# Expert FFN tail: the last quarter's finishing order, the combine's waits and PSUM banks, and an earlier start of the next layer's norm

A Trainium2 kernel in raw Bass, reviewed for correctness before it was run.

## The reference

~~~python
import math
import jax, jax.numpy as jnp
from jax import lax
import numpy as np
D_MODEL = 1024
BATCH = 1
SEQ = 512
DEPTH = 2
GRID_W = 64
CTX_LEN = 256
HEAD_DIM = 64
BLOCK = 128
EPS = 1e-6
ROPE_THETA = 10000.0
NEG_INF = -1e30
A_HEADS = 4
A_KV_HEADS = 2
WINDOW = 128
B_HEADS = 4
B_Q_RANK = 192
B_KV_RANK = 128
B_NOPE = 64
B_ROPE = 32
B_V = 64
C_HEADS = 4
C_QK = 32
C_V = 64
D_HEADS = 4
D_KV_HEADS = 2
N_EXPERTS = 16
CAPACITY_FACTOR = 2
D_EXPERT = 1024
A_COLS = A_HEADS * HEAD_DIM + 2 * A_KV_HEADS * HEAD_DIM
B_COLS = B_Q_RANK + B_KV_RANK + B_ROPE
C_COLS = 4 * C_HEADS * C_QK + C_HEADS * C_V
D_COLS = D_HEADS * HEAD_DIM + 2 * D_KV_HEADS * HEAD_DIM
IN_COLS = A_COLS + B_COLS + C_COLS + D_COLS
COL_SPLITS = (A_COLS, A_COLS + B_COLS, A_COLS + B_COLS + C_COLS)
MIX_WIDTH = A_HEADS * HEAD_DIM + B_HEADS * B_V + C_HEADS * C_V + D_HEADS * HEAD_DIM
kernel_name = "hybrid_parallel_heads_diffusion_block"
def rmsnorm(x, g):
    xf = x.astype(jnp.float32)
    y = xf * lax.rsqrt(jnp.mean(xf * xf, axis=-1, keepdims=True) + EPS)
    return (y * g.astype(jnp.float32)).astype(x.dtype)
def modulate(x, g, shift, scale):
    return rmsnorm(x, g) * (1 + scale) + shift
def adaln_params(cond, w_mod, b_mod):
    m = jax.nn.silu(cond) @ w_mod + b_mod
    return [t[..., None, :] for t in jnp.split(m, 6, axis=-1)]
def axial_rope_table(n_tokens, rot_dim):
    rows = n_tokens // GRID_W
    row = jnp.repeat(jnp.arange(rows), GRID_W)
    col = jnp.tile(jnp.arange(GRID_W), rows)
    quarter = rot_dim // 4
    inv_freq = ROPE_THETA ** (-jnp.arange(quarter, dtype=jnp.float32) / quarter)
    ang = jnp.concatenate([row[:, None] * inv_freq, col[:, None] * inv_freq], axis=-1)
    return jnp.cos(ang), jnp.sin(ang)
def apply_rope(x, table):
    cos, sin = table
    cos = cos[None, :, None, :].astype(x.dtype)
    sin = sin[None, :, None, :].astype(x.dtype)
    half = x.shape[-1] // 2
    x1, x2 = x[..., :half], x[..., half:]
    return jnp.concatenate([x1 * cos - x2 * sin, x1 * sin + x2 * cos], axis=-1)
def split_heads(t, n):
    return t.reshape(t.shape[0], t.shape[1], n, -1)
def merge_heads(t):
    return t.reshape(t.shape[0], t.shape[1], -1)
def dense_attention(q, k, v, scale, sink=None):
    b, sq, hq, dk = q.shape
    hkv = k.shape[2]
    g = hq // hkv
    nb = sq // BLOCK
    qb = q.reshape(b, nb, BLOCK, hkv, g, dk).transpose(1, 0, 2, 3, 4, 5)
    def one_block(qblk):
        s = jnp.einsum('bqhgd,bkhd->bhgqk', qblk, k).astype(jnp.float32) * scale
        if sink is not None:
            s_sink = jnp.broadcast_to(sink.astype(jnp.float32).reshape(1, hkv, g, 1, 1), s.shape[:-1] + (1,))
            p = jax.nn.softmax(jnp.concatenate([s, s_sink], axis=-1), axis=-1)[..., :-1]
        else:
            p = jax.nn.softmax(s, axis=-1)
        return jnp.einsum('bhgqk,bkhd->bqhgd', p.astype(v.dtype), v)
    o = lax.map(one_block, qb)
    return o.transpose(1, 0, 2, 3, 4, 5).reshape(b, sq, hq, v.shape[-1])
def window_attention_sink(q, k, v, k_ctx, v_ctx, sink, scale):
    b, s_len, hq, d = q.shape
    hkv = k.shape[2]
    g = hq // hkv
    nb = s_len // BLOCK
    pad = ((0, 0), (BLOCK, BLOCK), (0, 0), (0, 0))
    kp = jnp.pad(k, pad).reshape(b, nb + 2, BLOCK, hkv, d)
    vp = jnp.pad(v, pad).reshape(b, nb + 2, BLOCK, hkv, d)
    kb = jnp.concatenate([kp[:, :-2], kp[:, 1:-1], kp[:, 2:]], axis=2)
    vb = jnp.concatenate([vp[:, :-2], vp[:, 1:-1], vp[:, 2:]], axis=2)
    qb = q.reshape(b, nb, BLOCK, hkv, g, d)
    s_band = jnp.einsum('bnqhgd,bnkhd->bnhgqk', qb, kb).astype(jnp.float32) * scale
    qpos = jnp.arange(BLOCK)[:, None]
    kpos = jnp.arange(3 * BLOCK)[None, :] - BLOCK
    abs_k = (jnp.arange(nb) * BLOCK)[:, None, None] + kpos[None]
    valid = (jnp.abs(kpos - qpos) <= WINDOW)[None] & (abs_k >= 0) & (abs_k < s_len)
    s_band = jnp.where(valid[None, :, None, None], s_band, NEG_INF)
    s_ctx = jnp.einsum('bnqhgd,bkhd->bnhgqk', qb, k_ctx).astype(jnp.float32) * scale
    s_sink = jnp.broadcast_to(sink.astype(jnp.float32).reshape(1, 1, hkv, g, 1, 1), s_band.shape[:-1] + (1,))
    n_ctx = k_ctx.shape[1]
    p = jax.nn.softmax(jnp.concatenate([s_ctx, s_band, s_sink], axis=-1), axis=-1).astype(v.dtype)
    o = (jnp.einsum('bnhgqk,bkhd->bnqhgd', p[..., :n_ctx], v_ctx)
         + jnp.einsum('bnhgqk,bnkhd->bnqhgd', p[..., n_ctx:n_ctx + 3 * BLOCK], vb))
    return o.reshape(b, s_len, hq, d)
def mixer_a_qkv(p, rope):
    q, k, v = jnp.split(p, [A_HEADS * HEAD_DIM, (A_HEADS + A_KV_HEADS) * HEAD_DIM], axis=-1)
    q, k, v = split_heads(q, A_HEADS), split_heads(k, A_KV_HEADS), split_heads(v, A_KV_HEADS)
    if rope is not None:
        q, k = apply_rope(q, rope), apply_rope(k, rope)
    return q, k, v
def mixer_b_qkv(p, q_norm, w_uq, kv_norm, w_ukv, rope):
    cq, ckv, k_rope = jnp.split(p, [B_Q_RANK, B_Q_RANK + B_KV_RANK], axis=-1)
    q = split_heads(rmsnorm(cq, q_norm) @ w_uq, B_HEADS)
    kv = split_heads(rmsnorm(ckv, kv_norm) @ w_ukv, B_HEADS)
    q_nope, q_rope = q[..., :B_NOPE], q[..., B_NOPE:]
    k_nope, v = kv[..., :B_NOPE], kv[..., B_NOPE:]
    k_rope = k_rope[:, :, None, :]
    if rope is not None:
        q_rope, k_rope = apply_rope(q_rope, rope), apply_rope(k_rope, rope)
    k = jnp.concatenate([k_nope, jnp.broadcast_to(k_rope, k_nope.shape[:-1] + (B_ROPE,))], axis=-1)
    return jnp.concatenate([q_nope, q_rope], axis=-1), k, v
def mixer_c_qkv(p, rope):
    q, k, v = jnp.split(p, [2 * C_HEADS * C_QK, 4 * C_HEADS * C_QK], axis=-1)
    q, k = split_heads(q, 2 * C_HEADS), split_heads(k, 2 * C_HEADS)
    if rope is not None:
        q, k = apply_rope(q, rope), apply_rope(k, rope)
    v = jnp.repeat(split_heads(v, C_HEADS), 2, axis=2)
    return q, k, v
def diff_combine(o, lam_params, subln, layer):
    b, s_len = o.shape[:2]
    o = o.reshape(b, s_len, C_HEADS, 2, C_V)
    lam_init = 0.8 - 0.6 * math.exp(-0.3 * layer)
    lp = lam_params.astype(jnp.float32)
    lam = jnp.exp(jnp.sum(lp[0] * lp[1])) - jnp.exp(jnp.sum(lp[2] * lp[3])) + lam_init
    out = o[:, :, :, 0] - lam.astype(o.dtype) * o[:, :, :, 1]
    return merge_heads(rmsnorm(out, subln) * (1 - lam_init))
def mixer_d_qkv(p, q_norm, k_norm, rope):
    q, k, v = jnp.split(p, [D_HEADS * HEAD_DIM, (D_HEADS + D_KV_HEADS) * HEAD_DIM], axis=-1)
    q = rmsnorm(split_heads(q, D_HEADS), q_norm)
    k = rmsnorm(split_heads(k, D_KV_HEADS), k_norm)
    v = split_heads(v, D_KV_HEADS)
    if rope is not None:
        q, k = apply_rope(q, rope), apply_rope(k, rope)
    return q, k, v
def token_mixers(hl, hc, layer, with_ctx_out, w_in, a_sink, b_q_norm, b_w_uq, b_kv_norm, b_w_ukv,
                 c_lambda, c_subln, d_q_norm, d_k_norm, w_out, rope64, rope32):
    pa, pb, pc, pd = jnp.split(hl @ w_in, COL_SPLITS, axis=-1)
    ca, cb, cc, cd = jnp.split(hc @ w_in, COL_SPLITS, axis=-1)
    qa, ka, va = mixer_a_qkv(pa, rope64)
    qac, kac, vac = mixer_a_qkv(ca, None)
    qb, kb, vb = mixer_b_qkv(pb, b_q_norm, b_w_uq, b_kv_norm, b_w_ukv, rope32)
    qbc, kbc, vbc = mixer_b_qkv(cb, b_q_norm, b_w_uq, b_kv_norm, b_w_ukv, None)
    qc, kc, vc = mixer_c_qkv(pc, rope32)
    qcc, kcc, vcc = mixer_c_qkv(cc, None)
    qd, kd, vd = mixer_d_qkv(pd, d_q_norm, d_k_norm, rope64)
    qdc, kdc, vdc = mixer_d_qkv(cd, d_q_norm, d_k_norm, None)
    scale64 = HEAD_DIM ** -0.5
    scale_b = (B_NOPE + B_ROPE) ** -0.5
    scale_c = C_QK ** -0.5
    cat = lambda t_ctx, t_lat: jnp.concatenate([t_ctx, t_lat], axis=1)
    oa = window_attention_sink(qa, ka, va, kac, vac, a_sink, scale64)
    ob = dense_attention(qb, cat(kbc, kb), cat(vbc, vb), scale_b)
    oc = diff_combine(dense_attention(qc, cat(kcc, kc), cat(vcc, vc), scale_c), c_lambda, c_subln, layer)
    od = dense_attention(qd, cat(kdc, kd), cat(vdc, vd), scale64)
    out_lat = jnp.concatenate([merge_heads(oa), merge_heads(ob), oc, merge_heads(od)], axis=-1) @ w_out
    if not with_ctx_out:
        return out_lat, None
    oac = dense_attention(qac, kac, vac, scale64, sink=a_sink)
    obc = dense_attention(qbc, kbc, vbc, scale_b)
    occ = diff_combine(dense_attention(qcc, kcc, vcc, scale_c), c_lambda, c_subln, layer)
    odc = dense_attention(qdc, kdc, vdc, scale64)
    out_ctx = jnp.concatenate([merge_heads(oac), merge_heads(obc), occ, merge_heads(odc)], axis=-1) @ w_out
    return out_lat, out_ctx
def expert_choice_ffn(h, w_router, w_gate, w_up, w_down):
    b, n, d = h.shape
    cap = CAPACITY_FACTOR * n // N_EXPERTS
    logits = jnp.einsum('bnd,de->ben', h, w_router).astype(jnp.float32)
    affinity = jax.nn.softmax(logits, axis=1)
    gates, idx = lax.top_k(affinity, cap)
    xs = jax.vmap(lambda hb, ib: hb[ib])(h, idx)
    a = jnp.einsum('becd,edf->becf', xs, w_gate)
    u = jnp.einsum('becd,edf->becf', xs, w_up)
    y = jnp.einsum('becf,efd->becd', jax.nn.silu(a) * u, w_down) * gates[..., None].astype(h.dtype)
    return jax.vmap(lambda yb, ib: jnp.zeros((n, d), yb.dtype).at[ib.reshape(-1)].add(yb.reshape(-1, d)))(y, idx)
def setup_inputs(seed: int = 0) -> dict:
    key = jax.random.key(seed)
    ks = jax.random.split(key, 24)
    D, L = D_MODEL, DEPTH
    def nrm(i, shape, s):
        return jax.random.normal(ks[i], shape, jnp.float32) * s
    def gain(i, shape):
        return 1.0 + nrm(i, shape, 0.02)
    return {
        "x": nrm(0, (BATCH, SEQ, D), 1.0),
        "c": nrm(1, (BATCH, D), 1.0),
        "ctx": nrm(2, (BATCH, CTX_LEN, D), 1.0),
        "c_ctx": nrm(3, (D,), 1.0),
        "w_mod": nrm(4, (L, D, 6 * D), 0.5 * D ** -0.5),
        "b_mod": nrm(5, (L, 6 * D), 0.02),
        "g_attn": gain(6, (L, D)),
        "g_ffn": gain(7, (L, D)),
        "w_in": nrm(8, (L, D, IN_COLS), D ** -0.5),
        "a_sink": nrm(9, (L, A_HEADS), 0.5),
        "b_q_norm": gain(10, (L, B_Q_RANK)),
        "b_w_uq": nrm(11, (L, B_Q_RANK, B_HEADS * (B_NOPE + B_ROPE)), B_Q_RANK ** -0.5),
        "b_kv_norm": gain(12, (L, B_KV_RANK)),
        "b_w_ukv": nrm(13, (L, B_KV_RANK, B_HEADS * (B_NOPE + B_V)), B_KV_RANK ** -0.5),
        "c_lambda": nrm(14, (L, 4, C_QK), 0.1),
        "c_subln": gain(15, (L, C_V)),
        "d_q_norm": gain(16, (L, HEAD_DIM)),
        "d_k_norm": gain(17, (L, HEAD_DIM)),
        "w_out": nrm(18, (L, MIX_WIDTH, D), MIX_WIDTH ** -0.5),
        "w_router": nrm(19, (L, D, N_EXPERTS), D ** -0.5),
        "w_gate": nrm(20, (L, N_EXPERTS, D, D_EXPERT), D ** -0.5),
        "w_up": nrm(21, (L, N_EXPERTS, D, D_EXPERT), D ** -0.5),
        "w_down": nrm(22, (L, N_EXPERTS, D_EXPERT, D), D_EXPERT ** -0.5),
        "g_final": gain(23, (D,)),
    }
def reference(x, c, ctx, c_ctx, w_mod, b_mod, g_attn, g_ffn, w_in, a_sink, b_q_norm, b_w_uq,
              b_kv_norm, b_w_ukv, c_lambda, c_subln, d_q_norm, d_k_norm, w_out, w_router,
              w_gate, w_up, w_down, g_final):
    n_tokens = x.shape[1]
    rope64 = axial_rope_table(n_tokens, HEAD_DIM)
    rope32 = axial_rope_table(n_tokens, C_QK)
    xl, xc = x, ctx
    for l in range(DEPTH):
        last = l == DEPTH - 1
        sh_a, sc_a, gt_a, sh_f, sc_f, gt_f = adaln_params(c, w_mod[l], b_mod[l])
        csh_a, csc_a, cgt_a, csh_f, csc_f, cgt_f = adaln_params(c_ctx, w_mod[l], b_mod[l])
        hl = modulate(xl, g_attn[l], sh_a, sc_a)
        hc = modulate(xc, g_attn[l], csh_a, csc_a)
        out_lat, out_ctx = token_mixers(hl, hc, l, not last, w_in[l], a_sink[l], b_q_norm[l], b_w_uq[l],
                                        b_kv_norm[l], b_w_ukv[l], c_lambda[l], c_subln[l], d_q_norm[l],
                                        d_k_norm[l], w_out[l], rope64, rope32)
        xl = xl + gt_a * out_lat
        hl = modulate(xl, g_ffn[l], sh_f, sc_f)
        xl = xl + gt_f * expert_choice_ffn(hl, w_router[l], w_gate[l], w_up[l], w_down[l])
        if not last:
            xc = xc + cgt_a * out_ctx
            hc = modulate(xc, g_ffn[l], csh_f, csc_f)
            xc = xc + cgt_f * expert_choice_ffn(hc, w_router[l], w_gate[l], w_up[l], w_down[l])
    return rmsnorm(xl, g_final)
_drawn_inputs = setup_inputs
def setup_inputs(seed=0):
    import zlib
    import numpy as np
    out = dict(_drawn_inputs(seed))
    spreads = {}
    factors = {'g_attn': 8.0,
     'g_ffn': 5.832,
     'a_sink': 8.0,
     'b_q_norm': 8.0,
     'b_w_uq': 2.691,
     'b_kv_norm': 8.0,
     'c_lambda': 2.997,
     'c_subln': 8.0,
     'd_q_norm': 8.0,
     'd_k_norm': 8.0,
     'g_final': 2.905}
    for name, (base, spread) in spreads.items():
        noise = np.random.default_rng([zlib.crc32(name.encode()), seed]).standard_normal(out[name].shape)
        drawn = base * np.exp(spread * noise) if base else spread * noise
        out[name] = __import__('jax').numpy.asarray(drawn.astype(out[name].dtype))
    for name, factor in factors.items():
        out[name] = (out[name] * factor).astype(out[name].dtype)
    return out
~~~

## The kernel before

This version passed the check below.

Parts that the change does not touch are left out, as marked.

~~~python
import math
from contextlib import ExitStack
import concourse.bass as bass
import numpy as np
from concourse import mybir
f32 = mybir.dt.float32
f32r = mybir.dt.float32r
u32 = mybir.dt.uint32
ALU = mybir.AluOpType
ACT = mybir.ActivationFunctionType
AX = mybir.AxisListType
P = 128
D, L = 1024, 2
KD = D // P
CTX, LAT = 256, 512
TC, TL = CTX // P, LAT // P
TT = TC + TL
NTOK = CTX + LAT
EPS = 1e-6
NEG = -1e30
GRID_W = 64
HD = 64
B_NOPE, B_ROPE, B_QR, B_KVR = 64, 32, 192, 128
B_QK = B_NOPE + B_ROPE
C_QK = 32
IN_COLS = 2144
NE, FE = 16, 1024
CAP_L, CAP_C = 2 * LAT // NE, 2 * CTX // NE
QUAD = 4
NQ = NE // QUAD
COMBINED = ((NQ - 1,), tuple(range(NQ)))
SECTIONS = [("B", 512, B_QR, 352), ("A", 0, 256, 512), ("C2", 1376, 0, 256), ("D", 1632, 256, 512),
            ("C1", 864, 256, 512)]
STEPS = [(sec, t) for sec in range(len(SECTIONS)) for t in range(TT)]
NSTEP = len(STEPS)
SLOTS = 20
SCALE = [HD ** -0.5] * 4 + [B_QK ** -0.5] * 4 + [C_QK ** -0.5] * 8 + [HD ** -0.5] * 4
KTILE = [0] * 4 + [1, 2, 3, 4] + [5] * 4 + [6] * 4 + [7] * 4
LAST_SLOT = [0, 1, 2, 3, 4, 5, 6, 7, 9, 11, 13, 15, 16, 17, 18, 19]
TURNS = len(LAST_SLOT)
VCOL = [0] * 4 + [128, 128, 256, 256] + [384, 384, 512, 512] + [640] * 4
LAG = 3
OT_AT, OP_AT, QT_AT = (3,), (5, 8), (10, 12, 14, 16)
HALF = 3 * P
# ... lines 45 to 72 left out
QTILES = 16
Q_PLACE = {0: 0, 1: 4, 2: 8, 3: 12}
def attention_plan(tiles):
# ... lines 76 to 78 left out
    for s in range(n + LAG + 2):
# ... lines 80 to 82 left out
        if at in QT_AT and i + 1 < len(tiles):
            jobs.append(("Q", i + 1, QT_AT.index(at)))
        if i and s < n:
            if at in OT_AT:
                jobs.append(("T", i - 1, OT_AT.index(at)))
            if at in OP_AT:
                jobs.append(("O", i - 1, OP_AT.index(at)))
        mult = None
        if v is not None or s >= n:
            mult, waiting = waiting, v
        plan.append((s if s < n else None, v, mult, jobs, ready.get(s + 1)))
# ... lines 94 to 97 left out
def norm_steps(plan):
    at = {pv // TURNS: n for n, (_, _, pv, _, _) in enumerate(plan) if pv is not None and pv % TURNS == 11}
    at[max(at)] = 1 + max(n for n, entry in enumerate(plan) if entry[4] is not None)
    return {n: i for i, n in at.items()}
def uses_act(sec, t):
    return not (SECTIONS[sec][0] == "C1" and t >= TC)
def uses_dve(sec, t):
    name = SECTIONS[sec][0]
    return name in ("B", "D") or (name in ("A", "C1") and t >= TC)
ACT_DONE = np.cumsum([uses_act(*s) for s in STEPS])
DVE_DONE = np.cumsum([uses_dve(*s) for s in STEPS])
# ... lines 109 to 115 left out
MOD_FRONT = 4
MOD_LATE = (3 * L - MOD_FRONT) * KD
MOD_CHUNKS = [(l, r, k) for l in range(L) for r in range(3) for k in range(KD)]
MOD_AT = {(2 + 3 * g + i // 4, 2 * (i % 4) + 1): KD + g * KD + i for g in range(MOD_FRONT - 1) for i in range(KD)}
MOD_STEP = {n: at for at, n in MOD_AT.items()}
MOD_T_AT = {2 + 3 * g + 2: g + 1 for g in range(MOD_FRONT - 1)}
MOD_ADD_AT = {2 + 3 * g + 1: g + 1 for g in range(MOD_FRONT - 1)}
MOD_SLOTS = 3
K_ORDER = [j for tau in range(NSTEP + 3) for j in k_jobs(tau)]
NSTAGE = 12
TURN_AT = {(8, 1): (0,), (8, 2): (1,), (9, 0): (2,), (9, 1): (3,), (9, 2): (4,), (10, 0): (5,), (10, 1): (6,), (10, 2): (7,)}
TURN_AT_2 = {(8, 0): (0,), (8, 1): (1,), (9, 0): (2, 3), (9, 1): (4,), (10, 0): (5,), (10, 1): (6, 7)}
SUMS_STORED_AT, SUMS_LOADED_AT = 6, (NQ - 1) * NSTAGE + 6
def combine_jobs(tiles):
    return [(t, h) for t in tiles for h in range(2)]
V_C, V_CCTX, V_GATTN, V_BKV = 0, KD, 2 * KD, 2 * KD + L * KD
NVEC = V_BKV + L
LAM_AT = (6, 7, 8)
PAIRS = TT // 2
EARLY = {-1: (0, 1), 0: (2,), 1: (3, 4), 2: (5,)}
EVACS = {0: (0, 1, 2, 3, 4), 1: (5,)}
def jobs_through(plan, job):
    n = len(Q_PLACE)
# ... lines 139 to 144 left out
def backbone_program(nc, A, out):
    ctx = ExitStack()
    with ctx:
        def sb(name, cols, dt=f32, rows=P):
            return ctx.enter_context(nc.sbuf_tensor(name, [rows, cols], dt))
        def sem(name):
            return ctx.enter_context(nc.semaphore(name))
# ... lines 152 to 154 left out
        X = sb("X", TT * D)
# ... lines 156 to 161 left out
        ROPE, WUQ, WUKV, MASK = 0, 576, 1344, 1856
# ... lines 163 to 175 left out
        rn = sb("rn", 8)
        ss = sb("ss", 16)
        pw = sb("pw", 24)
        mx = sb("mx", 2 * SLOTS)
# ... lines 180 to 184 left out
        LI = sb("LI", 16)
        LG = sb("LG", 16)
        AR = 36864
# ... lines 188 to 190 left out
        M_RING = 6144
        FIN, FJ = 4096, 2048
# ... lines 193 to 195 left out
        KN = PX + 2560
        BN = PX + 3328
        KR = PX + 3648
        CQT, CKVT = PX + 3744, PX + 4000
        SQ = PX + 4128
        KT, VV, QN = 0, 6144, 10752
        QNW = 1152
        MS1, MS2 = QN + 640, 5 * NTOK
        QN_AT = {"A": 0, "B": 256, "C1": 640, "D": 896}
        QT, WOUT, PB, OS = 17664, 23808, 32000, 22784
        PT = (32000 + 3072, 32000 + 3840, OS + 256)
        SLOT = 2048
        AFTER_SCORES, AFTER_VALUES, AFTER_LOGITS = 1, 2, 3
        ARENA_SLOTS = [(ar, a) for a in (0, 6144, 8192, 10240, 12288, 14336, 2048, 4096, 16384, 18432, 20480, 22528, 24576)]
        RINGS = (ARENA_SLOTS[:11], [(X, 0), (tables, 0)] + ARENA_SLOTS + [(modrow, 0)])
        OPEN = ({0: AFTER_SCORES, 1: AFTER_VALUES, 6: AFTER_LOGITS}, {0: AFTER_SCORES, 3: AFTER_VALUES, 8: AFTER_LOGITS})
# ... lines 212 to 214 left out
        SW = (384, 256)
        NSLOT, NARENA = (11, 16), (11, 13)
        def places(l):
            at, p = NARENA[l] * SLOT, {}
            for name, cols in (("XST", KD * SW[l]), ("HID", SW[l] // P * D), ("HIDT", KD * SW[l]), ("XG", SW[l] // P * D),
                               ("STL", 2 * LAT + (CTX if l == 0 else 0))):
                p[name] = at
# ... lines 222 to 231 left out
        LIU = sb("LIU", 12, u32)
        pwa, pwr = sb("pwa", 8), sb("pwr", 8)
        TMP = 36608
        WRC, LG4 = 0, (KD + 1) * NE
        LGT = 35712
        LAMP = TMP
# ... lines 238 to 243 left out
        GF = PX + 1024 + P + 96
        vecf = ar[0:L * KD // 2, GF:GF + 256]
        psS = [ctx.enter_context(nc.psum_tensor(f"psS{i}", [P, 1024], f32)) for i in range(2)]
        psT = ctx.enter_context(nc.psum_tensor("psT", [P, 1024], f32))
        psO = ctx.enter_context(nc.psum_tensor("psO", [P, 512], f32))
        psM = ctx.enter_context(nc.psum_tensor("psM", [P, 512], f32))
        BANKS = [(psS[0], 0), (psS[0], 512), (psS[1], 0), (psS[1], 512), (psT, 0), (psT, 512), (psO, 0), (psM, 0)]
# ... lines 251 to 270 left out
        s_g = [sem(f"first_rows{i}") for i in range(3)]
        s_sum, s_addl, s_addc = sem("sums_moved"), sem("latent_rows_added"), sem("context_rows_added")
        s_xd, s_lgx, s_lgxc = sem("rows_stored"), sem("context_logits"), sem("context_logits_copied")
        def sems(l, names):
            return {n: sem(f"{n}_{l}") for n in names.split()}
        Z = [sems(l, "sq xn ht htev htevd proj pact pdve dsq bsq bt btev bs bsa bsd kn kpe kt "
                     "S nb P T PTa PTd O mj me gp ge cp ce") for l in range(L)]
        once = {n: sem(n) for n in "open want gd gt gtev rbp rb fg fgev yh yl wb wo lgev pe_ex prb at dup dupT ffn_done xready fxn_sq fxn xr lp st xt xtd lgp lgpc xp done silu prod hp Cn bn qs he y win0 win1 mixed Og xg".split()}
        for z in Z:
            z.update(once)
        s_w = [sem(f"ring_slot{i}") for i in range(max(NSLOT))]
        MOD_FILLS = [MOD_FRONT if i < KD else 0 for i in range(max(NSLOT))]
        NLOAD = NQ * NSTAGE * QUAD
        FIRST = (MOD_LATE, 0)
# ... lines 285 to 288 left out
            return s_w[i], 16 * (earlier + j // NSLOT[l] + 1)
        def late_bank(g):
            return 7 - (g - MOD_FRONT)
        def groups_done(l, q, st, g):
            return l * NQ * NSTAGE * (SW[0] // P) + (q * NSTAGE + st) * (SW[l] // P) + g + 1
        def exchanged_through(l, i, n):
            return 2 * ((l * TT + i) * 3 + n + 1)
        def hidden_tile(l, q, g):
            return l * NQ * (SW[0] // P) + q * (SW[l] // P) + g + 1
        def combine_index(l, q):
            return COMBINED[l].index(q)
        def split_tile(l, q, g):
            return l * len(COMBINED[0]) * (SW[0] // P) + combine_index(l, q) * (SW[l] // P) + g + 1
        block = ctx.enter_context(nc.Block())
        PLANS = [attention_plan(list(range(TT))), attention_plan(list(range(TC, TT)))]
        TILES = [list(range(TT)), list(range(TC, TT))]
        NCONST = 4 + 4 * L
        rows = nc.dram_tensor("normed_rows", (NTOK, D), f32).ap()
        sums = nc.dram_tensor("summed_rows", (NTOK, D), f32).ap()
        FP = [places(l) for l in range(L)]
        def rounded(name, cols, at):
            return nc.alloc_sbuf_tensor_at(name, [P, cols], f32r, offset=arena_at + 4 * at)
        assert FP[0]["STL"] == FP[1]["STL"]
        stl_r = rounded("selection_r", 2 * LAT + CTX, FP[0]["STL"])
        YHR = [rounded(f"output_high{l}", SW[l] // P * D, FP[l]["YH"]) for l in range(L)]
        YLR = [rounded(f"output_low{l}", SW[l] // P * D, FP[l]["YL"]) for l in range(L)]
        COMBINE_BANKS = ((6, 7), (6, 7, 0, 1, 2, 3))
        def combine_bank(q, n):
            banks = COMBINE_BANKS[q == NQ - 1]
            return banks[n % len(banks)]
        gfin = modrow[:, 2048:2048 + D]
        @block.sync
        def _(sp):
            def load(dst, src, s, columns=False):
                sp.dma_start(dst, src, allow_slow_non_contiguous=columns).then_inc(s, 16)
            def mod_chunk(n):
# ... lines 325 to 359 left out
            for l in range(L):
# ... lines 361 to 368 left out
                for sec, (_, c0, _, nc_) in enumerate(SECTIONS):
                    while l == 0 and mod_next[0] < len(MOD_CHUNKS) - MOD_LATE:
                        n = mod_next[0]
                        if sec < 2 or (n - MOD_SLOTS >= KD and MOD_STEP[n - MOD_SLOTS][0] >= (sec - 1) * TT):
                            break
                        mod_chunk(n)
# ... lines 375 to 395 left out
                for j in range(FIRST[l] + NLOAD):
# ... lines 397 to 403 left out
                    elif last >= 0:
                        st, e = divmod(last - FIRST[l], QUAD)
                        sp.wait_ge(z["done"], groups_done(l, 0, st, 2 if l == 0 else e // 2))
                    if j < FIRST[l]:
                        _, r, k = MOD_CHUNKS[MOD_FRONT * KD + j]
# ... lines 409 to 411 left out
                    if l == 0 and n == SUMS_STORED_AT * QUAD:
                        sp.wait_ge(z["xr"], TT)
                        sp.dma_start(sums.rearrange("(t p) d -> p t d", p=P), X[:, :].rearrange("p (t d) -> p t d", t=TT)).then_inc(s_sum, 16)
                    if l == 0 and n == SUMS_LOADED_AT * QUAD:
                        sp.wait_ge(s_addl, 16 * QUAD * (NQ - 1))
                        sp.wait_ge(s_addc, 16 * QUAD * (NQ - 1))
                        load(X[:, :].rearrange("p (t d) -> p t d", t=TT), sums.rearrange("(t p) d -> p t d", p=P), s_sum)
                    q, st, e = n // (NSTAGE * QUAD), n // QUAD % NSTAGE, n % QUAD
# ... lines 420 to 428 left out
        PBANKS = (2, 3)
        @block.gpsimd
        def _(pool):
# ... lines 432 to 440 left out
            for l in range(L):
# ... lines 442 to 459 left out
                def added(q):
                    if q == 0:
                        pool.wait_ge(s_sum, 16)
                        pool.wait_ge(z["lgev"], 1)
                    for e in range(QUAD):
                        g, p0 = e // 2, e % 2 * CAP_L
                        pool.wait_ge(z["y"], hidden_tile(l, q, g))
                        if q or e:
                            pool.wait_ge(s_addl, 16 * (QUAD * q + e))
# ... lines 469 to 472 left out
                        p0, c = e * CAP_C, NE + q * QUAD + e
                        pool.wait_ge(z["y"], hidden_tile(l, q, 2))
                        if q or e:
                            pool.wait_ge(s_addc, 16 * (QUAD * q + e))
# ... lines 477 to 501 left out
        def _(pe):
# ... lines 503 to 548 left out
            for l in range(L):
# ... lines 550 to 603 left out
                NB = PBANKS[l]
# ... lines 605 to 709 left out
                def early_logits(b, ts):
                    pe.wait_ge(z["xt"], l * TT + tiles.index(ts[-1]) + 1)
                    pe.wait_ge(z["xtd"], l * TT + tiles.index(ts[-1]) + 1)
                    n = len(ts) * P
                    for k in range(KD):
# ... lines 715 to 733 left out
                TAIL = tail_steps(PLANS[l], n_tiles - 1)
# ... lines 735 to 803 left out
                F = FP[l]
# ... lines 805 to 850 left out
                W = SW[l]
                NX = W // P
                CJ = combine_jobs(tl)
# ... lines 854 to 859 left out
                def turn_tokens(q, x):
                    b = 6 + x % 2
                    take(b)
                    pe.wait_ge(z["xg"], 16 * (l * (NQ - 1) * (SW[0] // P) + NX * q))
                    for i in range(NX):
                        last = tr(bank(b, col=i * P, w=P), features(F["XG"] + i * D, x))
                    last.then_inc(z["gp"], 1)
                    free[b] = (z["ge"], KD * q - 4 + x + 1)
                def turn_hidden(q, g):
                    pe.wait_ge(z["prod"], hidden_tile(l, q, g))
                    for b in range(2):
                        take(6 + b)
                        for c in range(4):
                            last = tr(bank(6 + b, col=c * P, w=P), features(F["HID"] + g * D, 4 * b + c))
                        last.then_inc(z["hp"], 1)
                        free[6 + b] = (z["he"], 2 * hidden_tile(l, q, g) - 1 + b)
                def combine(q):
                    c = combine_index(l, q)
                    pe.wait_ge(z["st"], l * len(COMBINED[0]) + c + 1)
                    pe.wait_ge(z["yl"], split_tile(l, q, NX - 1))
                    for n, (t, h) in enumerate(CJ):
                        b = combine_bank(q, n)
                        take(b)
                        groups = [2] if t < TC else [0, 1]
                        for g in groups:
                            a = 2 * LAT + t * P if g == 2 else g * LAT + (t - TC) * P
                            mm(bank(b), stl_r[:, a:a + P], view(yh_r, 0, P, 4 * h * W + g * P, (W, 4), (1, P)), g == groups[0], False)
                            r = g * D + h * 512
                            last = mm(bank(b), stl_r[:, a:a + P], yl_r[:, r:r + 512], False, g == groups[-1])
                        last.then_inc(z["cp"], 1)
                        free[b] = (z["ce"], c * len(CJ) + n + 1)
                def group(q, st, g):
                    m, kq = divmod(st, 4)
                    src = F["HIDT"] if m == 2 else F["XST"]
                    if st == 0 and q == 0:
                        pe.wait_ge(z["ge"], g + 1)
                        pe.wait_ge(z["gd"], 4 * l + g + 1)
                    elif st == 0:
                        pe.wait_ge(z["y"], hidden_tile(l, q - 1, g))
                        pe.wait_ge(z["ge"], KD * (q + 1) - 4)
                    elif q == 0 and m == 0 and g == 0:
                        pe.wait_ge(z["ge"], kq + 1)
                        pe.wait_ge(z["gd"], 4 * l + kq + 1)
                    elif st == 4:
                        pe.wait_ge(z["silu"], hidden_tile(l, q, g))
                    elif st == 8:
                        pe.wait_ge(z["he"], 2 * hidden_tile(l, q, g))
                    if g < 2:
                        experts, n, col = (2 * g, 2 * g + 1), CAP_L, 0
                        for e in experts:
                            pe.wait_ge(*slot_filled(l, (q * NSTAGE + st) * QUAD + e))
                    else:
                        experts, n, col = range(QUAD), CAP_C, 256
                    for h in range(2):
                        for k in range(2):
                            for e in experts:
                                a = src + (2 * kq + k) * W + col + e * n
                                r = ring(l, FIRST[l] + (q * NSTAGE + st) * QUAD + e, k * D + h * 512, 512)
                                p0 = n * (e - experts[0])
                                last = mm(bank(2 * g + h, p0, n), ar[:, a:a + n], r, kq == 0 and k == 0, kq == 3 and k == 1)
                    last.then_inc(z["done"], 1)
                for i in range(NX):
                    pe.wait_ge(s_g[i], 16 * (l + 1))
                    for x in range(KD):
                        if x == 5 and i == 0:
                            pe.wait_ge(z["lgev"], l + 1)
                        last = tr(bank(x, col=i * P, w=P), features(F["XG"] + i * D, x))
                        if i == NX - 1:
                            last.then_inc(z["gp"], 1)
                for b in (6, 7):
                    free[b] = (z["gd"], 4 * l + 4) if b == 7 else (z["ge"], 4)
                for q in range(NQ):
                    for st in range(NSTAGE):
                        for g in range(NX):
                            if st == 8 and g == 1 and wc:
                                turn_hidden(q, 2)
                            group(q, st, g)
                            if st == 7 and g == 1:
                                turn_hidden(q, 0)
                            if st == 7 and g == NX - 1:
                                turn_hidden(q, 1)
                            if q < NQ - 1:
                                for x in turns.get((st, g), ()):
                                    turn_tokens(q + 1, x)
                        if st == 0 and q - 1 in COMBINED[l]:
                            combine(q - 1)
                combine(NQ - 1)
                if l < L - 1:
                    pe.wait_ge(z["xready"], l + 1)
                    pe.sem_inc(z["ffn_done"], 1)
        @block.scalar
        def _(act):
# ... lines 952 to 962 left out
            for t in range(TT):
                act.wait_ge(s_xt[t // 2], 16)
                if t:
                    act.wait_ge(Z[0]["sq"], t)
                a_(ar[:, JUNK:JUNK + D], X[:, t * D:(t + 1) * D], ACT.Square, accum_out=ss[:, t:t + 1]).then_inc(Z[0]["sq"], 1)
            act.wait_ge(s_vt, 1)
            a_(sc[:, :], bank(0, w=2 * KD), ACT.Silu).then_inc(s_silu, 1)
# ... lines 970 to 974 left out
            for l in range(L):
# ... lines 976 to 1008 left out
                for tau in range(NSTEP + 4):
# ... lines 1010 to 1015 left out
                    if tau < NSTEP and uses_act(*STEPS[tau]):
# ... lines 1017 to 1022 left out
                        if name == "B":
                            if t:
                                act.wait_ge(z["bsq"], 2 * t if l == 0 else 2 * t - min(t, TC))
                            if not noq:
                                a_(ar[:, JUNK:JUNK + B_QR], bank(b, w=B_QR), ACT.Square, accum_out=ss[:, 6:7]).then_inc(z["bsq"], 1)
                            a_(ar[:, JUNK + 256:JUNK + 384], bank(b, col=B_QR, w=B_KVR), ACT.Square,
                               accum_out=ss[:, 7:8]).then_inc(z["bsq"], 1)
                            act.wait_ge(z["pdve"], t + 1)
                            act.sem_inc(z["pact"], 1)
# ... lines 1032 to 1104 left out
                def squares(i):
                    act.wait_ge(z["me"], jobs_through(PLANS[l], ("O", i, 1)))
                    t = tiles[i]
                    if i:
                        act.wait_ge(z["fxn_sq"], l * TT + i)
                    a_(ar[:, PB:PB + D], X[:, t * D:(t + 1) * D], ACT.Square, accum_out=ss[:, t:t + 1]).then_inc(z["fxn_sq"], 1)
                def store_rows(i):
                    t = tiles[i]
# ... lines 1113 to 1125 left out
                TAIL = tail_steps(PLANS[l], len(tiles) - 1)
                for step, (s, v, pv, jobs, ahead) in enumerate(PLANS[l]):
                    if v is not None:
                        i, u = divmod(v, TURNS)
                        act.wait_ge(z["T"], v + 1)
# ... lines 1131 to 1134 left out
                        a_(ar[:, a:a + w], psT[:, 0:w]).then_inc(z["PTa"], 1)
                    if s is not None:
                        i, slot = divmod(s, SLOTS)
                        par = i % 2 * SLOTS + slot
# ... lines 1139 to 1158 left out
                F, W = FP[l], SW[l]
# ... lines 1160 to 1181 left out
                NX = W // P
                NC = 2 * len(tl)
# ... lines 1184 to 1195 left out
                for q in range(NQ):
                    for g in range(NX):
                        act.wait_ge(z["done"], groups_done(l, q, 3, g))
                        if q and wc and g < 2:
                            act.wait_ge(s_addl, 16 * (QUAD * (q - 1) + 2 * (g + 1)))
                        elif q and wc:
                            act.wait_ge(s_addc, 16 * QUAD * q)
                        elif q:
                            act.wait_ge(z["ce"], q * NC)
                        for h in range(2):
                            a = F["HID"] + g * D + h * 512
                            last = a_(ar[:, a:a + 512], bank(2 * g + h), ACT.Silu)
                        last.then_inc(z["silu"], 1)
                    for x in range(KD if q < NQ - 1 else 0):
                        act.wait_ge(z["gp"], KD * (q + 1) + x + 1)
                        modulated(x, 6 + x % 2)
                    for g in range(NX if q in COMBINED[l] else 0):
                        act.wait_ge(z["y"], hidden_tile(l, q, g))
                        for h in range(2):
                            a = F["HID"] + g * D + h * 512
                            last = a_(view(YHR[l], 0, P, 4 * h * W + g * P, (W, 4), (1, P)), view(ar, 0, P, a, (P, 4), (1, P)))
                        last.then_inc(z["yh"], 1)
                done = Z[l + 1]["sq"] if l < L - 1 else s_fin0
                for n, t in enumerate(tl):
                    act.wait_ge(z["ce"], combine_index(l, NQ - 1) * NC + 2 * (n + 1))
                    if n:
                        act.wait_ge(done, n)
                    c = t if l < L - 1 else n
                    a_(ar[:, VV:VV + D], X[:, t * D:(t + 1) * D], ACT.Square,
                       accum_out=ss[:, c:c + 1]).then_inc(done, 1)
        @block.vector
        def _(dve):
            chain = [0]
            powers = [0]
            V = nc.vector
            def link(ins):
                chain[0] += 1
                ins.then_inc(s_dve, 1)
                dve.wait_ge(s_dve, chain[0])
            def rsqrt_begin(sums, n, count):
                link(V.tensor_scalar(pw[:, 0:n], sums, 1.0 / count, EPS, ALU.mult, ALU.add))
                powers[0] += 1
# ... lines 1238 to 1243 left out
            def rsqrt(sums, n, count):
                rsqrt_begin(sums, n, count)
                rsqrt_end(n)
            link(V.memset(pw[:, 0:16], 1.0))
# ... lines 1248 to 1300 left out
                c = lt * 48 + (0 if half == 32 else 32)
                w = TL * 48
                V.tensor_tensor(view(ar, 0, P, T1, (2 * half, heads), (half, 2), (1, half)),
                                src(0, (2 * half, heads), (half, 2), (1, half)),
                                view(tables, 0, P, ROPE + c, (0, heads), (0, 2), (1, half)), ALU.mult)
                V.tensor_tensor(view(ar, 0, P, T2, (2 * half, heads), (1, half)), src(half, (2 * half, heads), (1, half)),
                                view(tables, 0, P, ROPE + 2 * w + c, (0, heads), (1, half)), ALU.mult)
                link(V.tensor_tensor(view(ar, 0, P, T2 + half, (2 * half, heads), (1, half)), src(0, (2 * half, heads), (1, half)),
                                     view(tables, 0, P, ROPE + w + c, (0, heads), (1, half)), ALU.mult))
            for l in range(L):
                z = Z[l]
                def modulated_high(t):
                    dve.wait_ge(z["ht"], 2 * t + 2)
                    s = 0 if t >= TC else 1
                    for k in range(4, 8):
                        h = HT0 + k * NTOK + t * P
                        last = V.tensor_scalar(ar[:, h:h + P], bank(5 + 2 * (t % 2), col=(k - 4) * P, w=P),
                                               eff[:, l * 32 + s * 8 + k:l * 32 + s * 8 + k + 1],
                                               modcol[:, l * 96 + s * 8 + k:l * 96 + s * 8 + k + 1], ALU.mult, ALU.add)
                    last.then_inc(z["htevd"], 1)
                for g in range(PAIRS):
                    dve.wait_ge(z["sq"], 2 * g + 2)
                    rsqrt_begin(ss[:, 2 * g:2 * g + 2], 2, D)
                    if l and g:
                        modulated_high(g - 1)
                    rsqrt_end(2)
                    for t in (2 * g, 2 * g + 1):
                        V.tensor_scalar(ar[:, XN + t * D:XN + (t + 1) * D], X[:, t * D:(t + 1) * D], pwr[:, t % 2:t % 2 + 1], None,
                                        ALU.mult).then_inc(z["xn"], 1)
                if l == 0:
                    mod_rows(0)
                    mod_columns(0)
                for tau in range(NSTEP + 4):
                    for t in EVACS.get(tau, ()):
                        if l == 0 or t >= PAIRS - 1:
                            modulated_high(t)
                    if l == 0 and tau == TC:
# ... lines 1338 to 1346 left out
                    if tau < NSTEP and uses_dve(*STEPS[tau]):
# ... lines 1348 to 1356 left out
                        if name == "B":
                            dve.wait_ge(z["bsq"], 2 * (t + 1) if l == 0 else 2 * (t + 1) - min(t + 1, TC))
                            if not noq:
                                link(V.tensor_scalar(ss[:, 8:9], ss[:, 6:7], B_KVR / B_QR, None, ALU.mult))
                            else:
                                link(V.tensor_copy(ss[:, 8:9], ss[:, 7:8]))
                            link(V.tensor_copy(ss[:, 9:10], ss[:, 7:8]))
                            rsqrt(ss[:, 8:10], 2, B_KVR)
                            if t:
                                dve.wait_ge(z["bt"], t)
                            if not noq:
                                link(V.tensor_scalar(ar[:, BN:BN + B_QR], bank(b, w=B_QR), pwr[:, 0:1], None, ALU.mult))
                            link(V.tensor_scalar(ar[:, BN + B_QR:BN + 320], bank(b, col=B_QR, w=B_KVR), pwr[:, 1:2], None, ALU.mult))
# ... lines 1370 to 1377 left out
                        else:
                            heads, half = (16, 16) if name == "C1" else (6, 32)
                            nk = 256 if name == "C1" else 128
                            n = K_ORDER.index(tau)
                            kb = KN + n % 2 * 384
                            if name == "D":
# ... lines 1384 to 1386 left out
                                if noq:
                                    link(V.memset(ss[:, 10:14], 64.0))
                                link(V.tensor_reduce(ss[:, 10 + hq:16], view(ar, 0, P, SQ + q0, (64, 6 - hq), (1, 64)), AX.X, ALU.add))
                                dve.sem_inc(z["dsq"], 1)
                                rsqrt_begin(ss[:, 10:16], 6, HD)
                                link(V.tensor_tensor(ar[:, T0 + q0:T0 + 384], bank(b, col=q0, w=384 - q0),
                                                     gD[:, l * 384 + q0:l * 384 + 384], ALU.mult))
# ... lines 1394 to 1411 left out
                            else:
                                if not noq:
                                    link(V.tensor_copy(qv, src(*iv)))
                                link(V.tensor_copy(ar[:, kb:kb + nk], src(256, (1, nk))))
# ... lines 1416 to 1473 left out
                TAIL = tail_steps(PLANS[l], len(tiles) - 1)
# ... lines 1475 to 1486 left out
                NORM = norm_steps(PLANS[l])
                mj = len(Q_PLACE)
                for step, (s, v, pv, jobs, ahead) in enumerate(PLANS[l]):
# ... lines 1490 to 1507 left out
                    if s is not None:
# ... lines 1509 to 1511 left out
                        S = psS[s % 2]
# ... lines 1513 to 1568 left out
                F = FP[l]
                AFF, VAL, DUP = (F[n] for n in ("AFF", "VAL", "DUP"))
# ... lines 1571 to 1653 left out
                W = SW[l]
                NX = W // P
                CJ = combine_jobs(tl)
                HID, HIDT = F["HID"], F["HIDT"]
                yh_r, yl_r = YHR[l], YLR[l]
                def selection(q):
# ... lines 1660 to 1662 left out
                    if wc:
                        last = V.tensor_scalar(stl_r[:, 2 * LAT:2 * LAT + CTX], iota[:, 0:CTX], LI[:, q + 8:q + 9], None, ALU.is_equal)
                    last.then_inc(z["st"], 1)
                def combined(q, which=range(len(CJ))):
                    for n in which:
                        t, h = CJ[n]
                        dve.wait_ge(z["cp"], combine_index(l, q) * len(CJ) + n + 1)
                        a = t * D + h * 512
                        V.tensor_tensor(X[:, a:a + 512], X[:, a:a + 512], bank(combine_bank(q, n)), ALU.add).then_inc(z["ce"], 1)
                def gated(q, g):
                    dve.wait_ge(z["done"], groups_done(l, q, 7, g))
                    dve.wait_ge(z["silu"], hidden_tile(l, q, g))
                    for h in range(2):
                        a = HID + g * D + h * 512
                        last = V.tensor_tensor(ar[:, a:a + 512], ar[:, a:a + 512], bank(2 * g + h), ALU.mult)
                    last.then_inc(z["prod"], 1)
                def hidden(q, g):
                    for b in range(2):
                        dve.wait_ge(z["hp"], 2 * hidden_tile(l, q, g) - 1 + b)
                        V.tensor_copy(view(ar, 0, P, HIDT + 4 * b * W + g * P, (W, 4), (1, P)),
                                      bankv(6 + b, 0, P, 0, (P, 4), (1, P))).then_inc(z["he"], 1)
                def weighted(q, g):
                    dve.wait_ge(z["done"], groups_done(l, q, 11, g))
                    c = q + 8 if g == 2 else q * 2 + g
                    for h in range(2):
                        a = HID + g * D + h * 512
                        m = (D if g == 2 else 0) + h * 512
                        last = V.scalar_tensor_tensor(ar[:, a:a + 512], bank(2 * g + h), LG[:, c:c + 1], gtb[:, m:m + 512],
                                                      ALU.mult, ALU.mult)
                    last.then_inc(z["y"], 1)
                    if q not in COMBINED[l]:
                        return
                    dve.wait_ge(z["yh"], split_tile(l, q, g))
                    for h in range(2):
                        a = g * D + h * 512
                        yh = view(yh_r, 0, P, 4 * h * W + g * P, (W, 4), (1, P)).bitcast(f32)
                        last = V.tensor_tensor(view(yl_r, 0, P, a, (P, 4), (1, P)), view(ar, 0, P, HID + a, (P, 4), (1, P)), yh,
                                               ALU.subtract)
                    last.then_inc(z["yl"], 1)
                for x in range(1, KD, 2):
                    dve.wait_ge(z["gp"], x + 1)
# ... lines 1704 to 1709 left out
                for q in range(NQ):
                    if q - 1 in COMBINED[l]:
                        combined(q - 1)
                    if q in COMBINED[l]:
                        selection(q)
                    gated(q, 0)
                    gated(q, 1)
                    hidden(q, 0)
                    if wc:
                        gated(q, 2)
                    hidden(q, 1)
                    if wc:
                        hidden(q, 2)
                    for g in range(NX):
                        weighted(q, g)
                if l < L - 1:
                    dve.wait_ge(s_sum, 32)
                    combined(NQ - 1)
                    dve.wait_ge(z["ce"], len(COMBINED[l]) * len(CJ))
                    dve.sem_inc(z["xready"], 1)
            def final_root(g):
                dve.wait_ge(s_fin0, 2 * g + 2)
                rsqrt_begin(ss[:, 2 * g:2 * g + 2], 2, D)
            def final_rows(t):
                V.scalar_tensor_tensor(ar[:, FIN + t * D:FIN + (t + 1) * D], X[:, (TC + t) * D:(TC + t + 1) * D],
                                       pwr[:, t % 2:t % 2 + 1], gfin, ALU.mult, ALU.mult).then_inc(s_fin, 1)
            dve.wait_ge(s_x, 16 * (L + 1))
            combined(NQ - 1, range(6))
            final_root(0)
            combined(NQ - 1, range(6, 8))
            rsqrt_end(2)
            final_rows(0)
# ... lines 1742 to 1746 left out
INPUTS = ["x", "c", "ctx", "c_ctx", "w_mod", "b_mod", "g_attn", "g_ffn", "w_in", "a_sink", "b_q_norm", "b_w_uq", "b_kv_norm",
# ... lines 1748 to 1768 left out
def kernel(**inputs):
# ... lines 1770 to 1777 left out
    for name, a in given.items():
        arrays[f"in_{name}"] = a
        aps[name] = nc.dram_tensor(f"in_{name}", a.shape, _mybir.dt.from_np(a.dtype), kind="ExternalInput").ap()
    out = nc.dram_tensor("out_0", (1, LAT, D), _mybir.dt.float32, kind="ExternalOutput").ap()
# ... lines 1782 to 1785 left out
~~~

## The change

The change shortens the tail of each layer's expert FFN. In the last quarter of layer 0 the context group finishes first, so its combine matmuls can run while the latent groups are still being weighted and split, and its additions into `X` run before the last latent group is split. The combine waits for `yl` per job rather than once for all groups, and its last round rotates over all eight PSUM banks. The next layer's first root mean square begins before the last four combine additions.

~~~diff
--- before.py
+++ after.py
@@ -125,8 +125,10 @@
 NSTAGE = 12
 TURN_AT = {(8, 1): (0,), (8, 2): (1,), (9, 0): (2,), (9, 1): (3,), (9, 2): (4,), (10, 0): (5,), (10, 1): (6,), (10, 2): (7,)}
 TURN_AT_2 = {(8, 0): (0,), (8, 1): (1,), (9, 0): (2, 3), (9, 1): (4,), (10, 0): (5,), (10, 1): (6, 7)}
 SUMS_STORED_AT, SUMS_LOADED_AT = 6, (NQ - 1) * NSTAGE + 6
+def last_order(l):
+    return (2, 0, 1) if l == 0 else (0, 1)
 def combine_jobs(tiles):
     return [(t, h) for t in tiles for h in range(2)]
 V_C, V_CCTX, V_GATTN, V_BKV = 0, KD, 2 * KD, 2 * KD + L * KD
 NVEC = V_BKV + L
@@ -294,12 +296,14 @@
         def exchanged_through(l, i, n):
             return 2 * ((l * TT + i) * 3 + n + 1)
         def hidden_tile(l, q, g):
             return l * NQ * (SW[0] // P) + q * (SW[l] // P) + g + 1
+        def last_group(l, q, g):
+            return last_order(l).index(g) if q == NQ - 1 else g
         def combine_index(l, q):
             return COMBINED[l].index(q)
         def split_tile(l, q, g):
-            return l * len(COMBINED[0]) * (SW[0] // P) + combine_index(l, q) * (SW[l] // P) + g + 1
+            return l * len(COMBINED[0]) * (SW[0] // P) + combine_index(l, q) * (SW[l] // P) + last_group(l, q, g) + 1
         block = ctx.enter_context(nc.Block())
         PLANS = [attention_plan(list(range(TT))), attention_plan(list(range(TC, TT)))]
         TILES = [list(range(TT)), list(range(TC, TT))]
         NCONST = 4 + 4 * L
@@ -311,9 +315,9 @@
         assert FP[0]["STL"] == FP[1]["STL"]
         stl_r = rounded("selection_r", 2 * LAT + CTX, FP[0]["STL"])
         YHR = [rounded(f"output_high{l}", SW[l] // P * D, FP[l]["YH"]) for l in range(L)]
         YLR = [rounded(f"output_low{l}", SW[l] // P * D, FP[l]["YL"]) for l in range(L)]
-        COMBINE_BANKS = ((6, 7), (6, 7, 0, 1, 2, 3))
+        COMBINE_BANKS = ((6, 7), (6, 7, 4, 5, 0, 1, 2, 3))
         def combine_bank(q, n):
             banks = COMBINE_BANKS[q == NQ - 1]
             return banks[n % len(banks)]
         gfin = modrow[:, 2048:2048 + D]
@@ -875,13 +879,14 @@
                         free[6 + b] = (z["he"], 2 * hidden_tile(l, q, g) - 1 + b)
                 def combine(q):
                     c = combine_index(l, q)
                     pe.wait_ge(z["st"], l * len(COMBINED[0]) + c + 1)
-                    pe.wait_ge(z["yl"], split_tile(l, q, NX - 1))
                     for n, (t, h) in enumerate(CJ):
                         b = combine_bank(q, n)
                         take(b)
                         groups = [2] if t < TC else [0, 1]
+                        if h == 0:
+                            pe.wait_ge(z["yl"], split_tile(l, q, groups[-1]))
                         for g in groups:
                             a = 2 * LAT + t * P if g == 2 else g * LAT + (t - TC) * P
                             mm(bank(b), stl_r[:, a:a + P], view(yh_r, 0, P, 4 * h * W + g * P, (W, 4), (1, P)), g == groups[0], False)
                             r = g * D + h * 512
@@ -929,9 +934,9 @@
                 for b in (6, 7):
                     free[b] = (z["gd"], 4 * l + 4) if b == 7 else (z["ge"], 4)
                 for q in range(NQ):
                     for st in range(NSTAGE):
-                        for g in range(NX):
+                        for g in last_order(l) if (q, st) == (NQ - 1, NSTAGE - 1) else range(NX):
                             if st == 8 and g == 1 and wc:
                                 turn_hidden(q, 2)
                             group(q, st, g)
                             if st == 7 and g == 1:
@@ -1208,10 +1213,10 @@
                         last.then_inc(z["silu"], 1)
                     for x in range(KD if q < NQ - 1 else 0):
                         act.wait_ge(z["gp"], KD * (q + 1) + x + 1)
                         modulated(x, 6 + x % 2)
-                    for g in range(NX if q in COMBINED[l] else 0):
-                        act.wait_ge(z["y"], hidden_tile(l, q, g))
+                    for g in (last_order(l) if q == NQ - 1 else range(NX)) if q in COMBINED[l] else ():
+                        act.wait_ge(z["y"], hidden_tile(l, q, last_group(l, q, g)))
                         for h in range(2):
                             a = F["HID"] + g * D + h * 512
                             last = a_(view(YHR[l], 0, P, 4 * h * W + g * P, (W, 4), (1, P)), view(ar, 0, P, a, (P, 4), (1, P)))
                         last.then_inc(z["yh"], 1)
@@ -1306,8 +1311,11 @@
                 V.tensor_tensor(view(ar, 0, P, T2, (2 * half, heads), (1, half)), src(half, (2 * half, heads), (1, half)),
                                 view(tables, 0, P, ROPE + 2 * w + c, (0, heads), (1, half)), ALU.mult)
                 link(V.tensor_tensor(view(ar, 0, P, T2 + half, (2 * half, heads), (1, half)), src(0, (2 * half, heads), (1, half)),
                                      view(tables, 0, P, ROPE + w + c, (0, heads), (1, half)), ALU.mult))
+            def pair_root(z, g):
+                dve.wait_ge(z["sq"], 2 * g + 2)
+                rsqrt_begin(ss[:, 2 * g:2 * g + 2], 2, D)
             for l in range(L):
                 z = Z[l]
                 def modulated_high(t):
                     dve.wait_ge(z["ht"], 2 * t + 2)
@@ -1318,10 +1326,10 @@
                                                eff[:, l * 32 + s * 8 + k:l * 32 + s * 8 + k + 1],
                                                modcol[:, l * 96 + s * 8 + k:l * 96 + s * 8 + k + 1], ALU.mult, ALU.add)
                     last.then_inc(z["htevd"], 1)
                 for g in range(PAIRS):
-                    dve.wait_ge(z["sq"], 2 * g + 2)
-                    rsqrt_begin(ss[:, 2 * g:2 * g + 2], 2, D)
+                    if not l or g:
+                        pair_root(z, g)
                     if l and g:
                         modulated_high(g - 1)
                     rsqrt_end(2)
                     for t in (2 * g, 2 * g + 1):
@@ -1681,18 +1689,17 @@
                         dve.wait_ge(z["hp"], 2 * hidden_tile(l, q, g) - 1 + b)
                         V.tensor_copy(view(ar, 0, P, HIDT + 4 * b * W + g * P, (W, 4), (1, P)),
                                       bankv(6 + b, 0, P, 0, (P, 4), (1, P))).then_inc(z["he"], 1)
                 def weighted(q, g):
-                    dve.wait_ge(z["done"], groups_done(l, q, 11, g))
+                    dve.wait_ge(z["done"], groups_done(l, q, 11, last_group(l, q, g)))
                     c = q + 8 if g == 2 else q * 2 + g
                     for h in range(2):
                         a = HID + g * D + h * 512
                         m = (D if g == 2 else 0) + h * 512
                         last = V.scalar_tensor_tensor(ar[:, a:a + 512], bank(2 * g + h), LG[:, c:c + 1], gtb[:, m:m + 512],
                                                       ALU.mult, ALU.mult)
                     last.then_inc(z["y"], 1)
-                    if q not in COMBINED[l]:
-                        return
+                def rest(q, g):
                     dve.wait_ge(z["yh"], split_tile(l, q, g))
                     for h in range(2):
                         a = g * D + h * 512
                         yh = view(yh_r, 0, P, 4 * h * W + g * P, (W, 4), (1, P)).bitcast(f32)
@@ -1719,13 +1726,19 @@
                         gated(q, 2)
                     hidden(q, 1)
                     if wc:
                         hidden(q, 2)
-                    for g in range(NX):
+                    for g in last_order(l) if q == NQ - 1 else range(NX):
                         weighted(q, g)
+                        if q == NQ - 1 and l < L - 1 and g == last_order(l)[-1]:
+                            dve.wait_ge(s_sum, 32)
+                            combined(q, range(2 * TC))
+                        if q in COMBINED[l]:
+                            rest(q, g)
                 if l < L - 1:
-                    dve.wait_ge(s_sum, 32)
-                    combined(NQ - 1)
+                    combined(NQ - 1, range(2 * TC, len(CJ) - 4))
+                    pair_root(Z[l + 1], 0)
+                    combined(NQ - 1, range(len(CJ) - 4, len(CJ)))
                     dve.wait_ge(z["ce"], len(COMBINED[l]) * len(CJ))
                     dve.sem_inc(z["xready"], 1)
             def final_root(g):
                 dve.wait_ge(s_fin0, 2 * g + 2)
~~~

## The check

The check is the build for the chip, then a run in the instruction-level simulator with its race detector on. The run must end, and the outputs must be finite and agree with the reference within bounds. The ways it can end:

A. it passes
B. a data race: two accesses to the same memory (SBUF, PSUM or DRAM) that nothing orders, a PSUM bank conflict among them
C. a semaphore race: a wait that different increments can meet, or an increment or clear that is not ordered with a wait and can change what the wait sees
D. deadlock or hang: instructions wait on each other for ever, whether the build finds the cycle, the simulator stops, or the run times out
E. NaN or inf turns up in an output or on the way
F. wrong values: finite, but they differ from the reference by more than the check allows
G. a read of memory that was never written or still holds another tile's data, or an access out of bounds
H. the build refuses the kernel: no space, an operand or instruction that the hardware rules do not allow, or a check of the builder such as low-precision accumulation
I. the chip stops the program with an error

## The review, before the run

**Counts under the new order.** In layer 0, quarter 3, stage 11, PE issues groups 2, 0, 1.
- `done`: `weighted` waits on `groups_done(l, q, 11, last_group(l, q, g))`, so group 2 waits for the first increment of the stage, group 0 for the second and group 1 for the third. The loader's waits in layer 0 use index 2, the whole stage, and no layer-0 load waits on stage 47.
- `y`: nine increments precede quarter 3. ACT waits for 10, 11, 12 in the order 2, 0, 1, and DVE produces them in that order.
- `yh` and `yl`: `split_tile` gives 1 for group 2, 2 for group 0 and 3 for group 1, matching both producers.
- Layer 1 uses `(0, 1)`, so its counts do not move.

**Deadlock.** DVE runs `combined(q, range(4))` before `rest(3, 1)`. PE jobs 0 to 3 are context jobs and need only `yl` 1, which `rest(3, 2)` has already given. Jobs 4 onward need `yl` 3, which follows. `pair_root(Z[1], 0)` needs `sq` 2. ACT reaches that after `ce` 4, and those four additions are already issued. No cycle is found.

**PSUM banks.** Context jobs use 6, 7, 4, 5. Banks 4 and 5 were read by `weighted(3, 2)` before `yl` 1. Banks 0 to 3 are first taken at job 4, after `yl` 3, so both latent `weighted` calls have read them. Reuse at jobs 8 to 11 goes through `free[b] = (z["ce"], ...)`. In layer 1, banks 4 and 5 last held the first token transposes, and the `ge` and `gd` waits through `kq` 3 cover those.

**X, scratch and the norm.** `dve.wait_ge(s_sum, 32)` still precedes the first addition. ACT's squares overwrite `VV`, but ACT has by then waited for `y` 12, which follows every stage-11 group. No other root lies between the early `rsqrt_begin` and layer 1's `rsqrt_end(2)` in the code shown.

**Weight ring: the least trusted place.** The fill waits sit inside `group` under `if g < 2:`, as `pe.wait_ge(*slot_filled(l, (q * NSTAGE + st) * QUAD + e))`. The other branch is only `experts, n, col = range(QUAD), CAP_C, 256`, with no wait. Group 2 reads the slots of all four experts. It was safe only because groups 0 and 1 ran before it in the same stage and waited for experts 0, 1 and 2, 3.

The new loop, `for g in last_order(l) if (q, st) == (NQ - 1, NSTAGE - 1)`, calls `group(3, 11, 2)` first. `st` 11 also matches none of the waits at the head of `group`.

These matmuls read loads 188 to 191, which are ring entries 204 to 207 after `FIRST[0]` = 16. With 11 slots taken in rotation they sit in slots 6 to 9. PE's last waits on those slots were for entries 193 to 196, used in stages 8 and 9 of the quarter.

The loader's wait on `done` protects the old contents from being overwritten early. Nothing makes PE wait for the new contents. Stage 10's waits are on other slots' semaphores, and the Trainium skill's DMA page says sharing a queue does not order completions. The waits for these four slots come only in groups 0 and 1, after the reads.

So four SP DMA writes into the arena are unordered with sixteen PE matmul reads. Entry 207 is issued only after stage 9, so the load may really be in flight. The slots hold older finite weights, so wrong context sums are the secondary effect, and the race detector should report first. Layer 1 has no group 2 and is not exposed.

**Chances:** A 4%, B 88%, C 2%, D 2%, E 0.5%, F 2%, G 0.5%, H 0.5%, I 0.5%.

Forecast: B

## The result

The version failed with a data race.

~~~text
RaceCondition: Single-core race (core 0)
READ(arena) without proper synchronization with prior op WRITE(arena) that updates ring_slot6 to 368, but this READ only waited on ring_slot6 >= 352. The prior op is SDMA packets on HWDGE queue of SP (qSPDynamicHW) engines 0,1,2,3,4,5,6,7,8,9,10,11,12,13,14,15 (#267 on engine 0).
Prior Instruction I-552 :  SP DMACopy wait:S[done]>=135 out=[dt.float32@arena_set+2048:[[36864, 128], [1, 2048]]] in=[dt.float32@in_w_down_set+13369344:[[2048, 128], [1, 2048]]] queue=qSPDynamicHW mode=Copy oob_is_err=True cce_op=AluOpType.bypass single_packet=False ant_dge_precooked=True  update:S[ring_slot6]+=16
Current Instruction I-6394 :  PE Matmult out=[dt.float32@psT_set:[[1024, 32], [1, 512]]] in=[dt.float32@arena_set+2048:[[36864, 128], [1, 512]], dt.float32@arena_set+31232:[[36864, 128], [1, 32]]] start_tensor_calc=False stop_tensor_calc=False tile_size=(128, 32) tile_position=(0, 0) 
~~~

## The repair

A later version passed the same check. Against the failing version:

~~~diff
--- before.py
+++ after.py
@@ -909,18 +909,20 @@
                         pe.wait_ge(z["silu"], hidden_tile(l, q, g))
                     elif st == 8:
                         pe.wait_ge(z["he"], 2 * hidden_tile(l, q, g))
                     if g < 2:
                         experts, n, col = (2 * g, 2 * g + 1), CAP_L, 0
                         for e in experts:
                             pe.wait_ge(*slot_filled(l, (q * NSTAGE + st) * QUAD + e))
                     else:
                         experts, n, col = range(QUAD), CAP_C, 256
+                        for e in experts if (q, st) == (NQ - 1, NSTAGE - 1) else ():
+                            pe.wait_ge(*slot_filled(l, (q * NSTAGE + st) * QUAD + e))
                     for h in range(2):
                         for k in range(2):
                             for e in experts:
                                 a = src + (2 * kq + k) * W + col + e * n
                                 r = ring(l, FIRST[l] + (q * NSTAGE + st) * QUAD + e, k * D + h * 512, 512)
                                 p0 = n * (e - experts[0])
                                 last = mm(bank(2 * g + h, p0, n), ar[:, a:a + n], r, kq == 0 and k == 0, kq == 3 and k == 1)
                     last.then_inc(z["done"], 1)
                 for i in range(NX):
~~~

## Why

The fault is a lost fill wait on the expert weight ring in the last stage of layer 0.

In `group`, the only waits for loaded weights stand under `if g < 2:`, as `pe.wait_ge(*slot_filled(l, (q * NSTAGE + st) * QUAD + e))`. Group 0 waits for experts 0 and 1, group 1 for experts 2 and 3. The branch for group 2 sets `experts, n, col = range(QUAD), CAP_C, 256`, reads all four experts' slots and waits for none. Under `range(NX)` this was sound, because groups 0 and 1 of the same stage always ran first on the same PE stream.

The change makes the loop `for g in last_order(l) if (q, st) == (NQ - 1, NSTAGE - 1) else range(NX)`. In layer 0 `last_order` is `(2, 0, 1)`, so `group(3, 11, 2)` now runs before either wait.

The message can be counted out.
- Quarter 3, stage 11 is stage 47, so its loads are 188 to 191. `FIRST[0]` is `MOD_LATE`, 16, so they are ring entries 204 to 207.
- Entry 204 modulo 11 is slot 6, and `ARENA_SLOTS[6]` is arena column 2048, the address in both instructions.
- 204 // 11 is 18. With `earlier` equal to 4, the `MOD_FRONT` fills in `MOD_FILLS`, the target is 16 * (4 + 18 + 1) = 368. The definition of `earlier` is left out, but the message fits this value.
- Slot 6's previous user is entry 193, load 177, expert 1 of stage 8 in this quarter. Its target is 16 * (4 + 17 + 1) = 352, the last value PE had waited for.
- The loader may refill the slot after stage 44 is done: `groups_done(0, 0, 44, 2)` is 44 * 3 + 3 = 135, the DMA's `S[done]>=135`. That protects the old contents from the new write. It does not hold back the read of the new contents.
- The matmul writes 32 partitions of `psT` from column 0, which is bank 4, group 2, h 0, expert 0. If the omitted lines of `places` advance `at` by each size, `HIDT` is 28672. The stationary operand at 31232 is then `HIDT` + 6 * 384 + 256, that is `kq` 3, k 0.

So the first matmul of `group(3, 11, 2)` read slot 6 with nothing ordering it after the load. The loads in slots 7, 8 and 9 were exposed in the same way. The printed message reports slot 6 alone.

The repair adds two lines to the `else` branch: `for e in experts if (q, st) == (NQ - 1, NSTAGE - 1) else ():` and the same `pe.wait_ge(*slot_filled(...))`. PE now waits for all four fills before group 2's matmuls. This is a real cure, since the wait is for the full increment of exactly the loads being read.

It cannot deadlock: the four loads need `done` 135 or 138, from stages 8 and 9, which PE has already issued. In every other stage groups 0 and 1 still go first, and layer 1 has no group 2. The repeated waits in groups 0 and 1 are harmless. The repair touches nothing else, so the reordered counts, the eight combine banks, the split of `weighted` from `rest` and the early `pair_root` all stand in the version that passed.

The evidence does not show whether load 188 was still moving when the matmul read the slot, nor what the outputs would have been.

## On a chip

It could do harm on a chip: if PE overtook a load, it would multiply by the previous weights of the slot, or by a mixture of old and new, and the context rows would come out wrong without an error. The missing wait is in the code, and the Trainium skill's DMA page says that only the completion semaphore's full increment shows that the data has landed. How often PE would overtake the load there is not shown.

## The review in hindsight

The review was right, in letter and in place. The deciding step was to ask what had protected group 2's reads before, instead of only recounting the semaphores that the change renumbers. It found that the fill waits sit under `if g < 2:` and that group 2 "was safe only because groups 0 and 1 ran before it in the same stage".

It then gave the step numbers: ring entries 204 to 207 in slots 6 to 9, with PE's last waits on those slots for entries 193 to 196. The tool's pair 368 and 352 on slot 6 is entry 204 against entry 193.

It also separated the loader's `done` wait, which protects the old contents, from the missing wait for the new ones. Other areas it closed, among them the `y`, `yh` and `yl` counts, the combine banks and the early root, stayed unchanged in the version that passed. The evidence shows no real flaw in it.

## What to carry to other kernels

When a change reorders work within one engine's stream, list for each moved piece the waits that earlier pieces made on its behalf. A wait placed in one branch can guard reads in another only as long as the order holds.
For each ring slot, compare the semaphore target of the load being read with the last target that the reading engine has waited for. A producer's wait before refilling protects the old contents and says nothing about when the new ones may be read.
Renumbering the counts of the semaphores that carry the new order does not cover semaphores whose protection was implied by the old order.
